# A change to a kernel

A Trainium2 kernel in Tile. Each change is traced through the code before it is run; then its result is given, and at the end why.

## The inputs

From the reference program:

~~~python
D_MODEL = 1024
BATCH = 1
SEQ = 1024
DEPTH = 2
GRID_W = 64
CTX_LEN = 256
N_HEADS_A = 4
DH_A = 64
DV_A = 2 * DH_A
WIDTH_A = N_HEADS_A * DV_A
N_HEADS_B = 4
DK_B = 64
DV_B = 64
WIDTH_BK = N_HEADS_B * DK_B
WIDTH_B = N_HEADS_B * DV_B
FN_GROUPS = 4
FN_GROUP_DIM = 64
WIDTH_C = FN_GROUPS * FN_GROUP_DIM
MIX_WIDTH = WIDTH_A + WIDTH_B + WIDTH_C
PROJ_SIZES = (WIDTH_A, WIDTH_A, WIDTH_A, WIDTH_BK, WIDTH_BK, WIDTH_BK, WIDTH_B, WIDTH_B, WIDTH_C)
PROJ_WIDTH = 3 * WIDTH_A + 3 * WIDTH_BK + 2 * WIDTH_B + WIDTH_C
D_FF = 2816
CONV_W = 3
Q_BLOCK = 128
CHUNK = 64
ROPE_BASE = 10000.0
EPS = 1e-6
kernel_name = 'hybrid_diffattn_hgrn2_fnet_convffn_dit'
_drawn_inputs = setup_inputs
def setup_inputs(seed: int = 0) -> dict:
    key = jax.random.key(seed)
    ks = jax.random.split(key, 20)
    f32 = jnp.float32
    def nrm(k, shape, s):
        return s * jax.random.normal(k, shape, f32)
    return {
        'x': nrm(ks[0], (BATCH, SEQ, D_MODEL), 1.0),
        'c': nrm(ks[1], (BATCH, D_MODEL), 1.0),
        'ctx': nrm(ks[2], (BATCH, CTX_LEN, D_MODEL), 1.0),
        'c_ctx': nrm(ks[3], (D_MODEL,), 1.0),
        'w_ada': nrm(ks[4], (DEPTH, D_MODEL, 6 * D_MODEL), 0.5 * D_MODEL ** -0.5),
        'b_ada': nrm(ks[5], (DEPTH, 6 * D_MODEL), 0.02),
        'norm1_w': 1.0 + nrm(ks[6], (DEPTH, D_MODEL), 0.05),
        'norm2_w': 1.0 + nrm(ks[7], (DEPTH, D_MODEL), 0.05),
        'w_in': nrm(ks[8], (DEPTH, D_MODEL, PROJ_WIDTH), D_MODEL ** -0.5),
        'lam_qk': nrm(ks[9], (DEPTH, 4, DH_A), 0.1),
        'subln_w': 1.0 + nrm(ks[10], (DEPTH, DV_A), 0.05),
        'lb_param': nrm(ks[11], (DEPTH, 2, WIDTH_BK), 0.5),
        'hgrn_norm_w': 1.0 + nrm(ks[12], (DEPTH, DV_B), 0.05),
        'w_fnet': nrm(ks[13], (DEPTH, WIDTH_C, WIDTH_C), WIDTH_C ** -0.5),
        'w_out': nrm(ks[14], (DEPTH, MIX_WIDTH, D_MODEL), MIX_WIDTH ** -0.5),
        'w_up': nrm(ks[15], (DEPTH, D_MODEL, 2 * D_FF), D_MODEL ** -0.5),
        'conv_w': jnp.array([0.0, 1.0, 0.0], f32)[None, :, None] + nrm(ks[16], (DEPTH, CONV_W, 2 * D_FF), 0.2),
        'conv_b': nrm(ks[17], (DEPTH, 2 * D_FF), 0.02),
        'w_down': nrm(ks[18], (DEPTH, D_FF, D_MODEL), D_FF ** -0.5),
        'final_norm_w': 1.0 + nrm(ks[19], (D_MODEL,), 0.05),
    }
def setup_inputs(seed=0):
    import zlib
    import numpy as np
    out = dict(_drawn_inputs(seed))
    spreads = {}
    factors = {'norm1_w': 2.907,
     'lam_qk': 8.0,
     'subln_w': 4.249,
     'hgrn_norm_w': 8.0,
     'conv_b': 6.539,
     'norm2_w': 4.65}
    for name, (base, spread) in spreads.items():
        noise = np.random.default_rng([zlib.crc32(name.encode()), seed]).standard_normal(out[name].shape)
        drawn = base * np.exp(spread * noise) if base else spread * noise
        out[name] = __import__('jax').numpy.asarray(drawn.astype(out[name].dtype))
    for name, factor in factors.items():
        out[name] = (out[name] * factor).astype(out[name].dtype)
    return out
~~~

## The kernel

This version passes the check below. Parts that the changes do not touch are left out, as marked.

~~~python
import math
from contextlib import ExitStack
import concourse.bass as bass
import concourse.tile as tile
from concourse import mybir
from concourse._compat import with_exitstack
F32 = mybir.dt.float32
BF16 = mybir.dt.bfloat16
F32R = mybir.dt.float32r
AF = mybir.ActivationFunctionType
ALU = mybir.AluOpType
AX = mybir.AxisListType
PSUM = bass.MemoryType.PSUM
P = 128
D = 1024
KD = D // P
CTX = 256
LAT = 1024
T = CTX + LAT
DEPTH = 2
NH = 4
# ... lines 22 to 24 left out
SG = 256
# ... lines 26 to 28 left out
DFF = 2816
NF = DFF // P
EPS = 1e-6
LAT_CH = [(256, 512), (768, 512)]
CTX_CH = [(0, 256)]
# ... lines 34 to 49 left out
W_TILES = [*range(8), *range(12, 18), *range(20, 24)]
WT = {n: i for i, n in enumerate(W_TILES)}
# ... lines 52 to 57 left out
def backbone(ctx: ExitStack, tc: tile.TileContext, xt, cvec, wada, wada0, win, winv, wout, wup, wdown, wfn,
             small, lam4, cst, rope, dft, chm, out, dbg=None):
    nc = tc.nc
    V, S, G, PE, DMA = nc.vector, nc.scalar, nc.gpsimd, nc.tensor, nc.sync
    cp = ctx.enter_context(tc.tile_pool(name="const", bufs=1))
    wp = ctx.enter_context(tc.tile_pool(name="w", bufs=3))
    dp = ctx.enter_context(tc.tile_pool(name="dram", bufs=1, space=bass.MemoryType.DRAM))
    cs = cp.tile([P, NCST], F32, name="cs")
    sm = cp.tile([P, NSM], F32, name="sm")
    DMA.dma_start(out=sm, in_=small)
    DMA.dma_start(out=cs, in_=cst)
# ... lines 69 to 77 left out
    pj = [dp.tile([NH, 2, P, T], F32, name=f"pj{l}") for l in range(DEPTH)]
    gd = [dp.tile([2, P, T], F32, name=f"gd{l}") for l in range(DEPTH)]
    ud = [dp.tile([2, P, T], F32, name=f"ud{l}") for l in range(DEPTH)]
# ... lines 81 to 95 left out
    def load_w(src, n=1024):
        raw = wp.tile([P, 1024], F32, tag="wr", bufs=2, name="wr")
        DMA.dma_start(out=raw[:, :n], in_=src)
        hi = wp.tile([P, 1024], F32R, tag="wh", name="wh")
        S.copy(out=hi[:, :n], in_=raw[:, :n])
        lo = wp.tile([P, 1024], F32R, tag="wl", bufs=2, name="wl")
        G.tensor_tensor(out=lo[:, :n], in0=raw[:, :n], in1=hi[:, :n], op=ALU.subtract)
# ... lines 103 to 109 left out
    def ada_tiles(fp, l, s, tiles, cb, eng_of, junks):
        for n in tiles:
            raw = fp.tile([P, D], F32, tag="adaw", bufs=3, name="adaw")
            DMA.dma_start(out=raw, in_=wada[l, n])
            for si in s:
                acc = mod[l][si][:, n:n + 1]
                if eng_of() is V:
                    V.scalar_tensor_tensor(out=junks[0], in0=raw, scalar=1.0, in1=cb[si], op0=ALU.mult, op1=ALU.mult, accum_out=acc)
                else:
                    G.tensor_tensor(out=junks[1], in0=raw, in1=cb[si], op=ALU.mult)
                    S.activation(out=junks[1], in_=junks[1], func=AF.Copy, accum_out=acc)
    silus = []
    def ada_start(pool, psp, wpools):
        cb = []
        for s in range(2):
            t = pool.tile([P, D], F32, tag=f"cb{s}", bufs=1, name="cb")
# ... lines 126 to 136 left out
        ws, raws = [], []
# ... lines 138 to 148 left out
        for i in range(4):
            n0 = i * 2
# ... lines 151 to 169 left out
            o = SM["b_ada", 0] + n0
            for s in range(2):
                V.tensor_tensor(out=mod[0][s][:, n0:n0 + 2], in0=tp[:, :, s], in1=sm[:, o:o + 2], op=ALU.add)
                mod_bias(0, s, 8 + n0, 10 + n0)
                mod_scale(0, s, 0, n0, n0 + 2)
        yield
    def ada_quarters(pool, l, s, tiles, cqs, raws):
        part = pool.tile([P, len(s), 4, len(tiles)], F32, tag=f"part{len(s)}{len(tiles)}", bufs=1, name="part")
        for q in range(4):
            for si in s:
                DMA.dma_start(out=cqs[si], in_=csd[si, q * 256:(q + 1) * 256].partition_broadcast(P))
            for i, n in enumerate(tiles):
                raw = raws[i % len(raws)]
                DMA.dma_start(out=raw, in_=wada[l, n, :, q * 256:(q + 1) * 256])
                after = yield
                for si in s:
                    junk = pool.tile([P, 256], BF16, tag="adaj", bufs=1, name="adaj")
                    with tc.issue_after(after):
                        V.scalar_tensor_tensor(out=junk, in0=raw, scalar=1.0, in1=cqs[si], op0=ALU.mult, op1=ALU.mult,
                                               accum_out=part[:, si, q, i:i + 1])
        n0, n1 = tiles[0], tiles[-1] + 1
        for si in s:
            m = mod[l][si][:, n0:n1]
            V.tensor_tensor(out=m, in0=part[:, si, 0], in1=part[:, si, 1], op=ALU.add)
# ... lines 194 to 216 stand in the diff
                V.tensor_tensor(out=m, in0=m, in1=part[:, si, q], op=ALU.add)
            mod_bias(l, si, n0, n1)
    def load_c(places):
        for s, t in enumerate(places):
            DMA.dma_start(out=t, in_=csd[s].partition_broadcast(P))
        return places
    def mod_bias(l, s, n0, n1):
        o = SM["b_ada", l]
        V.tensor_tensor(out=mod[l][s][:, n0:n1], in0=mod[l][s][:, n0:n1], in1=sm[:, o + n0:o + n1], op=ALU.add)
    def mod_scale(l, s, which, k0=0, k1=KD):
        o = SM["n1" if which == 0 else "n2", l]
        part = 1 if which == 0 else 4
        V.scalar_tensor_tensor(out=scl[l][s][:, which * 8 + k0:which * 8 + k1], in0=mod[l][s][:, part * 8 + k0:part * 8 + k1],
                               scalar=1.0, in1=sm[:, o + k0:o + k1], op0=ALU.add, op1=ALU.mult)
    def ranges(with_ctx):
        return [(256, 1024, 0)] + ([(0, 256, 1)] if with_ctx else [])
    class Rstd:
        def __init__(self, acc, tmp):
            self.acc, self.tmp, self.seen, self.more = acc, tmp, set(), {}
        def add(self, x, t0, n, eng=None):
            r = slice(t0, t0 + n)
            if t0 in self.seen:
                sq = self.tmp(n)
                S.activation(out=sq[:, :n], in_=x[:, r], func=AF.Square)
                if eng is PE:
                    self.more.setdefault(t0, []).append(sq)
                    return
                (eng or V).tensor_tensor(out=self.acc[:, r], in0=self.acc[:, r], in1=sq[:, :n], op=ALU.add)
# ... lines 245 to 254 left out
    def four(name, side):
        es = ExitStack()
        return es, [es.enter_context(tc.tile_pool(name=f"{name}{i}", bufs=1, side=side)) for i in range(4)]
    def htiles(hps):
        return [tuple(hps[k // 2].tile([P, T], F32R, tag=f"{t}{k}", name=t) for t in ("hh", "hl")) for k in range(KD)]
    def modulated(xs, rs, l, which, chunks, tmp, hs, ks=range(KD), even=0):
# ... lines 261 to 275 left out
    def spill(ep, dst):
        def f(ps, t0, n):
            st = ep.tile([P, 512], F32, tag="st", name="st")
            S.copy(out=st[:, :n], in_=ps)
            DMA.dma_start(out=dst[:, t0:t0 + n], in_=st[:, :n])
        return f
# ... lines 282 to 286 left out
    def opening(l, hs, ep, pops, ws, steps):
        nts = OPEN
        acc, done = {}, {}
        for ks, chunks in steps:
            for t0, n in chunks:
                for k in ks:
                    for (nt, isq), w in zip(nts, ws):
                        if isq and l == DEPTH - 1 and t0 < CTX:
                            continue
                        key = nt, t0
                        if key not in acc:
                            acc[key], done[key] = pops[t0 >= CTX].tile([P, 512], F32, tag="o", name="o"), 0
                        for a, b in terms3([(w, k * P, hs[k])]):
                            PE.matmul(acc[key][:, :n], lhsT=a, rhs=b[:, t0:t0 + n], start=(done[key] == 0), stop=(done[key] == 3 * KD - 1))
                            done[key] += 1
                for nt, isq in nts:
                    if done.get((nt, t0)) == 3 * KD:
                        spill(ep, pj[l][0, isq])(acc[nt, t0][:, :n], t0, n)
    def mixers(l, hs, hpool, epool, ep, hside, oside):
        last = l == DEPTH - 1
# ... lines 307 to 320 stand in the diff
                    for k in range(4):
                        for wi, hi in ((0, 0), (0, 1), (1, 0)):
                            terms.append((wi, hs[i * 4 + k][hi], w[wi][:, k * 256:(k + 1) * 256]))
                terms.sort(key=lambda x: x[0])
                for i in range(0, T // P, 2):
                    ps = psg.tile([P, 2, 256], F32, tag="g", name="gv")
                    for z in range(2):
                        for m, (_, a, b) in enumerate(terms):
                            PE.matmul(ps[:, z, :], lhsT=a[:, (i + z) * P:(i + z + 1) * P], rhs=b, start=(m == 0), stop=(m == len(terms) - 1))
# ... lines 330 to 352 stand in the diff
                rps = [rpool.__enter__()]
                zls = {}
                def ztiles(i):
# ... lines 356 to 360 left out
                def late(h):
# ... lines 362 to 365 left out
                    W, nb = (512, 2)
                    for isq in range(2):
                        for t0, n in ([] if isq and last else CTX_CH) + [(CTX + a, W) for a in range(0, LAT, W)]:
                            cs_ = slice(t0, t0 + n)
                            raw = rpp.tile([P, W], F32, tag="raw", bufs=nb, name="raw")
                            DMA.dma_start(out=raw[:, :n], in_=pj[l][h, isq, :, cs_])
                            lw = rpp.tile([P, W], F32R, tag="lw", bufs=nb, name="lw")
                            if t0 >= CTX:
                                rot = lw.bitcast(F32)
                                for b in range(4):
                                    DMA.dma_start(out=rot[b * 32:b * 32 + 32, :], in_=pj[l][h, isq, (b ^ 1) * 32:(b ^ 1) * 32 + 32, cs_])
                                for a in range(0, W, 512):
                                    r = slice(a, a + 512)
                                    rp = rpp.tile([P, 2, 512], F32, tag="rp", name="rp")
                                    DMA.dma_start(out=rp, in_=rope[isq, :, :, t0 - CTX + a:t0 - CTX + a + 512])
# ... lines 381 to 395 left out
                with tc.tile_pool(name=f"fnet{l}", bufs=1, side=oside) as fp:
# ... lines 397 to 412 left out
        with tc.tile_pool(name=f"att{l}", bufs=2, side=hside) as ap, tc.tile_pool(name=f"psa{l}", bufs=2, space=PSUM) as pst, \
                tc.tile_pool(name=f"psb{l}", bufs=2, space=PSUM) as ptt, \
                tc.tile_pool(name=f"ropes{l}", bufs=1, side=hside) as rp:
# ... lines 416 to 426 left out
        G.tensor_scalar(out=mp[:, 0, :n], in0=x[:, :n], scalar1=1.0, scalar2=None, op0=ALU.mult)
        G.tensor_tensor(out=mp[:, 1, :n], in0=x[:, :n], in1=mp[:, 0, :n], op=ALU.subtract)
        DMA.dma_start(out=mgd[l][k, :, :, t0:t0 + n].rearrange("i p t -> p i t"), in_=mp[:, :, :n].bitcast(F32))
# ... lines 430 to 432 left out
        V.scalar_tensor_tensor(out=mp[:, 1, :n], in0=ps[:, :n], scalar=scale, in1=mp[:, 0, :n], op0=ALU.mult, op1=ALU.subtract)
        DMA.dma_start(out=mgd[l][k, :, :, t0:t0 + n].rearrange("i p t -> p i t"), in_=mp[:, :, :n].bitcast(F32))
# ... lines 435 to 438 left out
    def wout_all(l, xs, ms, psp, pcp, xsrc, norm, ada, over, before_last):
        last = l == DEPTH - 1
        lo = 256 if last else 0
        late = None
        for ds in [[0, 1]] + [[d] for d in range(2, KD - 2)] + [[KD - 2, KD - 1]]:
# ... lines 444 to 453 left out
            for t0, n in ctx_ + LAT_CH if end else LAT_CH + ctx_:
                r = slice(t0, t0 + n)
                for d, w in zip(ds, ws):
                    ps = psp.tile([P, 512], F32, tag="s", name="gl") if t0 else pcp.tile([P, 256], F32, tag="gc", bufs=2, name="gc")
                    for i, (a, b) in enumerate(terms3([(w, k * P, m) for k, m in ms[:-1]]) + terms3([(w, k * P, m) for k, m in ms[-1:]])):
                        with tc.issue_after(over.ins):
                            PE.matmul(ps[:, :n], lhsT=a, rhs=b[:, r], start=(i == 0), stop=(i == 3 * KD - 1))
                    V.scalar_tensor_tensor(out=xs[d][:, r], in0=ps[:, :n], scalar=modcol(l, 0 if t0 else 1, 2, d), in1=xs[d][:, r],
                                           op0=ALU.mult, op1=ALU.add)
                    DMA.dma_start(out=xmd[l][d, :, r], in_=xs[d][:, r])
                    if late:
                        norm.finish(psp.tile([P, 512], F32, tag="s", name="ss"), *late)
                        yield late
                        late = None
                    norm.add(xs[d], t0, n)
                if end:
                    late = (t0, n)
            for _ in ds[:-1] or ds:
                next(ada, None)
        norm.finish(psp.tile([P, 512], F32, tag="s", name="ss"), *late)
        yield late
    def logsig(gp, ps, n, want_m):
        w = gp.tile([P, 512], F32, tag="w", bufs=2, name="w")
        S.activation(out=w[:, :n], in_=ps, func=AF.Abs)
        S.activation(out=w[:, :n], in_=w[:, :n], func=AF.Exp, scale=-1.0)
        S.activation(out=w[:, :n], in_=w[:, :n], func=AF.Ln, bias=one_t)
        g = gp.tile([P, 512], F32, tag="g", bufs=2, name="g")
        V.scalar_tensor_tensor(out=g[:, :n], in0=ps, scalar=0.0, in1=w[:, :n], op0=ALU.min, op1=ALU.subtract)
# ... lines 482 to 488 stand in the diff
        uw = gp.tile([P, 2, T], F32, tag="uw", name="uw")
        tb = gp.tile([P, 2, NCK], F32, tag="tb", name="tb")
        q = gp.tile([P, T], F32, tag="q", name="q")
        vt = gp.tile([P, T // P, P], F32, tag="vt", name="vt")
        ds = gp.tile([P, 2, NCK, CH], F32, tag="ds", name="ds")
        def zev(d):
            def f(ps, t0, n):
                g, m = logsig(gp, ps, n, True)
                if last:
# ... lines 498 to 511 left out
                if d == 1:
                    V.tensor_tensor(out=uw[:, 1, t0:t0 + n], in0=uw[:, 1, t0:t0 + n], in1=g[:, :n], op=ALU.subtract)
# ... lines 514 to 516 left out
        def gev(ps, t0, n):
            g, _ = logsig(gp, ps, n, False)
# ... lines 519 to 532 left out
            kt = gp.tile([P, 2, SG], F32, tag="A", bufs=2, name="kt")
# ... lines 534 to 562 left out
        for i in range(1, NCK - 1):
            for d in range(2):
                c, c1 = orders[d][i], orders[d][i - 1]
                V.scalar_tensor_tensor(out=ds[:, d, c, :], in0=ds[:, d, c1, :], scalar=dec[:, d, c:c + 1], in1=ds[:, d, c, :],
                                       op0=ALU.mult, op1=ALU.add)
        before = [{orders[d][i]: orders[d][i - 1] for i in range(1, NCK)} for d in range(2)]
        for t0, n in segs(qch):
            g0, ng, c0, nk = t0 // P, n // P, t0 // CH, n // CH
            e2 = gp.tile([P, 2, SG], F32, tag="A", bufs=2, name="e2")
# ... lines 572 to 580 left out
            for lev in range(NLEV):
                A = gp.tile([P, SG], F32, tag=f"LA{lev}", bufs=1, name="LA")
                if lev < NLEV - 1:
# ... lines 584 to 586 left out
                    E = gp.tile([P, 2, SG], F32, tag="E", bufs=2, name="E")
# ... lines 588 to 620 left out
            for g in range(ng):
                for j in range(2):
                    a0 = (2 * g + j) * CH
                    c = c0 + 2 * g + j
                    for i in range(2):
                        for h in range(2):
                            todo = [d for d in range(2) if c in before[d]]
                            if i < len(todo):
                                d, r = todo[i], halves[h]
                                PE.matmul(ops[h][r, a0:a0 + CH], lhsT=ds[r, d, before[d][c], :], rhs=qp[r, d, a0:a0 + CH],
# ... lines 631 to 641 left out
            sq = gp.tile([P, SG], F32, tag="sq", bufs=1, name="sq")
            S.activation(out=sq[:, :n], in_=o[:, :n], func=AF.Square)
            ss = psx.tile([P, 512], F32, tag="x", name="ss")
            PE.matmul(ss[:, :n], lhsT=bdiag, rhs=sq[:, :n], start=True, stop=True)
            S.activation(out=sq[:, :n], in_=ss[:, :n], func=AF.Ln, scale=1.0 / 64, bias=eps_t)
            S.activation(out=sq[:, :n], in_=sq[:, :n], func=AF.Exp, scale=-0.5)
            hw = SM["hg", l]
            gt = gp.tile([P, SG], F32, tag="gt", bufs=1, name="gt")
            DMA.dma_start(out=gt[:, :n], in_=gd[l][p, :, t0:t0 + n])
# ... lines 651 to 658 stand in the diff
        cm = fp.tile([P, 2, 2, P], F32, name="cm")
        DMA.dma_start(out=cm, in_=chm)
        for t0, L, s in ranges(with_ctx):
            H, Q = L // 2, L // 4
# ... lines 663 to 671 left out
            for i in range(2):
                u = fp.tile([P, L], F32, tag=f"u{s}", name="u")
                DMA.dma_start(out=u[:, :L], in_=ud[l][i, :, t0:t0 + L])
# ... lines 675 to 679 left out
                V.tensor_tensor(out=uo[:, 1:H], in0=f, in1=b, op=ALU.subtract)
                V.memset(uo[:, 0:H + 1:H], 0.0)
                fa = fp.tile([P, 4, Q], F32, tag=f"fa{s}", name="fa")
                for a, (t, op) in enumerate(((ue, ALU.add), (ue, ALU.subtract), (uo, ALU.subtract), (uo, ALU.add))):
# ... lines 684 to 691 left out
                u2 = fp.tile([P, 3], F32, tag="u2", bufs=2, name="u2")
# ... lines 693 to 725 left out
    def attention(l, ap, zs, more, pst, ptt):
        last = l == DEPTH - 1
# ... lines 728 to 793 left out
        def turn_(i, b):
            w = keep[i]
            if b == 0:
                w["at"] = ap.tile([P, 10, P], F32, tag="at", name="at")
# ... lines 798 to 804 left out
        def product(i):
            h, qs = work[i]
            w, hd = keep[i], heads[h]
            m, a = len(qs), qs[0]
            op = ptt.tile([P, 2, P], F32, tag="t", name="op")
            nb = w["nk"] // P
            for k in range(m):
                for j in range(nb):
                    heads["mm"] = PE.matmul(op[:, k, :], lhsT=w["at"][:, k * nb + j, :], rhs=hd["vt"][:, j, :], start=(j == 0), stop=(j == nb - 1))
            V.tensor_copy(out=hd["oh"][:, a:a + m, :], in_=op[:, :m, :])
            for qt in qs:
                jk = ap.tile([P, P], F32, tag="jk", name="jk")
                S.activation(out=jk, in_=hd["oh"][:, qt, :], func=AF.Square, accum_out=hd["st"][:, 2, qt:qt + 1])
# ... lines 818 to 854 left out
    class Blocks:
        def __init__(self, l, xs, rs, hs, db):
            self.l, self.xs, self.rs, self.hs, self.db = l, xs, rs, hs, db
            self.B11 = [tuple(h[:, H0] for h in hs[k]) for k in range(4)]
            self.B21 = [tuple(h[:, H0] for h in hs[4 + k]) for k in range(4)]
            self.B22 = [tuple(h[:, H1] for h in hs[4 + k]) for k in range(4)]
# ... lines 861 to 873 left out
        def add(self, chunk):
            t0, n = chunk
            l, xs, r = self.l, self.xs, slice(t0, t0 + n)
# ... lines 877 to 906 left out
            for k in range(4):
                if k % 2:
                    V.tensor_tensor(out=b21[k], in0=b21[k], in1=b11[k], op=ALU.subtract)
                else:
                    V.scalar_tensor_tensor(out=b21[k], in0=b21[k], scalar=b2[k], in1=b11[k], op0=ALU.add, op1=ALU.subtract)
                self.parts(b22[k], b2[k], *self.B22[k])
        def split(self, eng, x, to):
            S.copy(out=to[0], in_=x)
            eng.tensor_tensor(out=to[1], in0=x, in1=to[0], op=ALU.subtract)
        def fourth(self, pool):
            self.T4 = [tuple(pool.tile([P, 512], F32R, tag=f"t4{k}{i}", name="t4") for i in range(2)) for k in range(4)]
            for k in range(4):
                self.split(G, self.xs[4 + k][:, H0], self.T4[k])
    def prep_act(l, hs, raw, f, late=None):
        last = l == DEPTH - 1
        DMA.dma_start(out=raw[:, 256 if last else 0:], in_=actd[l][f, :, 256 if last else 0:])
        ah, al = hs[f % KD]
        def some(r):
            S.copy(out=ah[:, r], in_=raw[:, r])
            G.tensor_tensor(out=al[:, r], in0=raw[:, r], in1=ah[:, r], op=ALU.subtract)
        if late is None:
            some(slice(256 if last else 0, T))
        else:
            some(slice(256, T))
            if not last:
                late.append(lambda: some(slice(0, 256)))
        return ah, al
    def phase_up(l, blocks, psp, pcp, fp, nrm, q, p1, cvs, rest):
        last = l == DEPTH - 1
# ... lines 936 to 942 stand in the diff
        def fill(after, n):
            for _ in range(n):
                try:
# ... lines 946 to 956 stand in the diff
        def product(ps, w, c, ops, first):
            todo = [(w[i], k, ops[k][j]) for i, k, j in [(0, k, j) for k in range(4) for j in range(2)] + [(1, k, 0) for k in range(4)]]
            for i, (a, k, b) in enumerate(todo):
                PE.matmul(ps, lhsT=a[:, c + k * P:c + (k + 1) * P], rhs=b, start=(first and i == 0), stop=(i == len(todo) - 1), skip_group_check=True)
        def context(w):
            if last:
                return None
            ps = pcp.tile([P, 256], F32, tag="gc", bufs=2, name="gc")
            for h in range(2):
                product(ps, w, h * 512, [tuple(x[:, 0:256] for x in hs[h * 4 + k]) for k in range(4)], h == 0)
# ... lines 967 to 992 stand in the diff
            w = split(q)
            j.B = bank("pB")
            def p6():
                product(j.E, w, 0, blocks.T2, False)
                S.copy(out=u1[:, q2], in_=j.E)
            def p5():
                product(j.B, w, 512, blocks.T1, True)
                S.copy(out=u2[:, q2], in_=j.B)
            for x in (p5, p6) if j.f == 0 else (p6, p5):
                x()
# ... lines 1003 to 1009 stand in the diff
            w = split(j.r2, q2 if last and j.f else slice(0, 1024))
            if j.f == 0:
                j.D = bank("pD")
                for h, ops in enumerate((blocks.B11, blocks.B21)):
                    product(j.D, w, h * 512, ops, h == 0)
                S.copy(out=u2[:, q1], in_=j.D)
            j.c2 = context(w)
            if j.f:
                product(j.E, w, 512, blocks.T4, False)
                S.copy(out=u2[:, q1], in_=j.E)
# ... lines 1020 to 1023 left out
        def conv(nt, u, c):
            cv = nextcv()
            tap = [sm[:, cw + nt * 3 + j:cw + nt * 3 + j + 1] for j in range(3)]
            for src, t0, n in ([] if last else [(c, 0, 256)]) + [(u, 256, 1024)]:
                S.activation(out=cv[:, t0:t0 + n], in_=src, func=AF.Identity, scale=tap[1], bias=sm[:, cb + nt:cb + nt + 1])
                V.scalar_tensor_tensor(out=cv[:, t0 + 1:t0 + n], in0=src[:, 0:n - 1], scalar=tap[0], in1=cv[:, t0 + 1:t0 + n], op0=ALU.mult, op1=ALU.add)
                done = V.scalar_tensor_tensor(out=cv[:, t0:t0 + n - 1], in0=src[:, 1:n], scalar=tap[2], in1=cv[:, t0:t0 + n - 1], op0=ALU.mult, op1=ALU.add)
# ... lines 1031 to 1059 stand in the diff
            if f == NF - 1:
# ... lines 1061 to 1070 stand in the diff
        lo = 256 if last else 0
        def fill(after, n):
            for _ in range(n):
                try:
                    rest.send(after.ins)
                except StopIteration:
                    pass
        def down(fs):
            ws = [(load_w(wdown[l, f]), a) for f, a in fs]
            for d in range(KD):
                terms = terms3([(w, d * P, act) for w, act in ws])
                for t0, n in LAT_CH + ([] if last else CTX_CH):
                    r = slice(t0, t0 + n)
                    ps = psp.tile([P, 512], F32, tag="s", name="gl") if t0 else pcp.tile([P, 256], F32, tag="gc", bufs=2, name="gc")
                    for j, (a, b) in enumerate(terms):
# ... lines 1086 to 1092 stand in the diff
            chunks = LAT_CH[:1] + [(768, 256), (1024, 256)] if last else LAT_CH + CTX_CH
            for ci, (t0, n) in enumerate(chunks):
                r = slice(t0, t0 + n)
                step = 4 if ci == 0 else 1
                for d0 in range(0, KD, step):
                    dd = range(d0, min(KD, d0 + step))
# ... lines 1099 to 1103 left out
                    for d in dd:
                        V.scalar_tensor_tensor(out=xs[d][:, r], in0=pss[d], scalar=modcol(l, 0 if t0 else 1, 5, d), in1=xs[d][:, r],
                                               op0=ALU.mult, op1=ALU.add)
                        norm.add(xs[d], t0, n, G if ci < 2 and d % 2 == 0 else PE if t0 == 1024 and d > 3 else V)
                        if before and d == (3 if n == 512 else 6):
                            norm.finish(psp.tile([P, 512], F32, tag="s", name="ss"), *before)
                before = (t0, n)
            return before
        for d in range(KD):
            DMA.dma_start(out=xs[d][:, lo:], in_=xmd[l][d, :, lo:])
        def prep(f):
            return f, prep_act(l, hs, cvs[f % len(cvs)], f)
        todo = list(enumerate(acts)) + [prep(f) for f in (2, 3)]
        for f in range(0, NF - 2, 2):
            down(todo[:2])
            todo = todo[2:]
            todo += [prep(f_) for f_ in range(f + 4, min(f + 6, NF))]
        for _ in rest:
# ... lines 1122 to 1125 left out
    def eng():
        turn[0] += 1
        return G if turn[0] % 3 == 1 else V
    xpool = tc.tile_pool(name="x0", bufs=1, side="right")
    xp = xpool.__enter__()
    xs = [xp.tile([P, T], F32, tag=f"x{k}", name="xs") for k in range(KD)]
    prepool = tc.tile_pool(name="pre0", bufs=1, side="right")
    pre = prepool.__enter__()
    n1 = tc.tile_pool(name="n1", bufs=1, side="right")
# ... lines 1135 to 1166 left out
    epool = tc.tile_pool(name="stage0", bufs=2, side="left")
    ep = epool.__enter__()
    def steps0():
        there = {LAT_CH[0]: 0}
        for k in range(0, KD, 2):
            late = {2: LAT_CH[1], 4: CTX_CH[0]}.get(k)
# ... lines 1173 to 1184 left out
    if True:
        lq = ntmp().rearrange("p (l i d) -> p l i d", l=DEPTH, d=DH)
        DMA.dma_start(out=lq, in_=lam4)
        lt = ntmp()[:, :256].rearrange("p (l i d) -> p l i d", l=DEPTH, d=DH)
        V.tensor_tensor(out=lt, in0=lq[:, :, 0:4:2, :], in1=lq[:, :, 1:4:2, :], op=ALU.mult)
        ls = pre.tile([P, DEPTH, 2], F32, tag="ls", name="ls")
        V.tensor_reduce(out=ls, in_=lt, axis=AX.X, op=ALU.add)
# ... lines 1192 to 1195 left out
        for l in range(DEPTH):
            li = 0.8 - 0.6 * math.exp(-0.3 * l)
            V.tensor_tensor(out=nlam[:, l:l + 1], in0=ls[:, l, 1:2], in1=ls[:, l, 0:1], op=ALU.subtract)
# ... lines 1199 to 1202 left out
        V.tensor_tensor(out=lw[:, 0, :], in0=x0, in1=x1, op=ALU.max)
        V.tensor_tensor(out=lw[:, 1, :], in0=x0, in1=lw[:, 0, :], op=ALU.subtract)
        V.tensor_tensor(out=lw[:, 2, :], in0=x1, in1=lw[:, 0, :], op=ALU.subtract)
# ... lines 1206 to 1210 left out
        V.tensor_tensor(out=lx[:, 0, :], in0=lx[:, 1, :], in1=lx[:, 2, :], op=ALU.add)
        S.activation(out=lx[:, 0, :], in_=lx[:, 0, :], func=AF.Ln)
        V.tensor_tensor(out=lbt[:, 0, :], in0=lw[:, 2, :], in1=lx[:, 0, :], op=ALU.subtract)
        V.tensor_tensor(out=lbt[:, 1, :], in0=lw[:, 1, :], in1=lx[:, 0, :], op=ALU.subtract)
# ... lines 1215 to 1230 stand in the diff
        cqs = [pool.tile([P, 256], F32, tag=f"cq{i}", name="cq") for i in range(2)]
        raws = [pool.tile([P, 256], F32, tag=f"adaq{i}", name="adaq") for i in range(2)]
        yield from ada_quarters(pool, 0, (0, 1), range(40, 48), cqs, raws)
# ... lines 1234 to 1241 stand in the diff
        last = l == DEPTH - 1
        src = [xt[k] for k in range(KD)] if l == 0 else [xsd[k] for k in range(KD)]
        hside, oside = ("left", "right")[::1 - 2 * (l % 2)]
        ms, mpools, over = mixers(l, hs, hpool, epool, ep, hside, oside)
        held = []
        def pool(name, side, bufs=1):
            held.append(tc.tile_pool(name=f"{name}{l}", bufs=bufs, side=side))
            return held[-1].__enter__()
        def close():
            held.pop().__exit__(None, None, None)
        nrm = pool("nrm", hside)
        base = len(held)
        pspool = tc.tile_pool(name=f"psbc{l}", bufs=8 if last else 6, space=PSUM)
        psp = pspool.__enter__()
        pcpool = tc.tile_pool(name=f"psc{l}", bufs=2, space=PSUM)
        pcp = pcpool.__enter__() if not last else None
        acc = nrm.tile([P, T], F32, name="acc")
        q = nrm.tile([P, 1024], F32, name="q")
        p1 = nrm.tile([P, 512], F32, name="p1")
# ... lines 1261 to 1264 left out
                return squares[n][-1]
            return Rstd(acc, tmp)
        norm = norm_of()
        hs = [m for _, m in ms]
# ... lines 1269 to 1278 stand in the diff
            blocks.room(place.__enter__())
        mark("wout")
        for chunk in wout_all(l, xs, ms, psp, pcp, src, norm, ada, over, before_last):
            mark(f"norm2_{l}")
            blocks.add(chunk)
            mark("wout")
        xa.__exit__(None, None, None)
        fourth = tc.tile_pool(name=f"t4{l}", bufs=1, side=hside)
        blocks.fourth(fourth.__enter__())
# ... lines 1288 to 1290 left out
        mark(f"ffn_{l}")
        cvs = [fp.tile([P, T], F32, name=f"cv{i}") for i in range(2)] + [acc]
        rest = none(None) if last else ada_rest(fp)
        acts = phase_up(l, blocks, psp, pcp, fp, nrm, q, p1, cvs, rest)
# ... lines 1295 to 1301 stand in the diff
            p_.__exit__(None, None, None)
        tp_ = pool("tmp", hside)
        def ftmp():
            return tp_.tile([P, T], F32, tag="t", bufs=3, name="t")
        if not last:
# ... lines 1307 to 1309 left out
            for k in range(KD):
                DMA.dma_start(out=xsd[k][:, CTX:], in_=xs[k][:, CTX:])
            hpool, hps = four(f"h{l + 1}", oside)
            hs = htiles(hps)
            epool = tc.tile_pool(name=f"stage{l + 1}", bufs=2, side=oside)
            ep = epool.__enter__()
            modulated(xs, rs, l + 1, 0, LAT_CH, ftmp, hs)
            pspool, pops, ps0 = open_psum(l + 1)
            def steps():
                mark("open1")
                yield range(KD), LAT_CH[:1]
                norm.finish(ps0.tile([P, 512], F32, tag="a", bufs=2, name="ss"), *late)
                mark("norm1_1")
                modulated(xs, rs, l + 1, 0, [late], ftmp, hs)
                mark("open1")
                yield range(KD), LAT_CH[1:]
                yield range(KD), [late]
            opening(l + 1, hs, ep, pops, [load_w(win[l + 1, nt]) for nt, _ in OPEN], steps())
# ... lines 1328 to 1374 left out
    for si, L in enumerate((LAT, CTX)):
# ... lines 1376 to 1383 left out
    for si, L in enumerate((LAT, CTX)):
# ... lines 1385 to 1387 left out
def _layout(np, i):
    A = np.ascontiguousarray
# ... lines 1390 to 1444 left out
~~~

## The check

Each version is built for the chip and then run in the instruction-level simulator with its race detector on. The run must end, and the outputs must be finite and agree with the reference within bounds. A version can fail by a data race, a semaphore race, a deadlock, NaN or inf, wrong values, a read of memory that it has not written, or a refusal by the build. The simulator fills memory that was never written with NaN and refuses most reads of bytes that still belong to an earlier tile. Tile gives a tile its slot at its first write; tiles of one tag take their slots in the order in which the code first writes them, while other ready work may be reordered; a deadlock over slots is found when the kernel is built.

## Change 1, to the kernel above

~~~diff
--- before.py
+++ after.py
@@ -194,23 +194,23 @@
             for q in (2, 3):
                 V.tensor_tensor(out=m, in0=m, in1=part[:, si, q], op=ALU.add)
             mod_bias(l, si, n0, n1)
-    def ada_halves(pool, l, tiles):
+    def ada_halves(pool, l, conds, tiles):
         part = pool.tile([P, 2, 4, len(tiles)], F32, tag="part", name="part")
         for q in range(4):
             cb = pool.tile([P, 2, 256], F32, tag="kts", bufs=2, name="cq")
-            for si in range(2):
+            for si in conds:
                 DMA.dma_start(out=cb[:, si, :], in_=csd[si, q * 256:(q + 1) * 256].partition_broadcast(P))
             for i in range(0, len(tiles), 2):
                 raw = pool.tile([P, 2, 256], F32, tag="kts", bufs=2, name="adaq")
                 DMA.dma_start(out=raw, in_=wada[l, tiles[i]:tiles[i] + 2, :, q * 256:(q + 1) * 256].rearrange("i p k -> p i k"))
                 for j in range(2):
-                    for si in range(2):
+                    for si in conds:
                         junk = pool.tile([P, NLEV, CH], F32, tag="mk", bufs=2, name="adaj")[:, 0:4, :]
                         V.scalar_tensor_tensor(out=junk.rearrange("p l t -> p (l t)"), in0=raw[:, j, :], scalar=1.0, in1=cb[:, si, :], op0=ALU.mult, op1=ALU.mult,
                                                accum_out=part[:, si, q, i + j:i + j + 1])
                 yield
         n0, n1 = tiles[0], tiles[-1] + 1
-        for si in range(2):
+        for si in conds:
             m = mod[l][si][:, n0:n1]
             V.tensor_tensor(out=m, in0=part[:, si, 0], in1=part[:, si, 1], op=ALU.add)
             for q in (2, 3):
@@ -307,14 +307,16 @@
         both = LAT_CH + CTX_CH
         qch = LAT_CH if last else both
         with tc.tile_pool(name=f"psx{l}", bufs=3, space=PSUM) as psx, tc.tile_pool(name=f"psg{l}", bufs=3, space=PSUM) as psg:
-            def gemm(nt, chunks, evac):
+            def gemm(nt, chunks, evac, also=()):
                 w = load_w(win[l, nt])
                 for t0, n in chunks:
                     ps = psg.tile([P, 512], F32, tag="g", name="g")
                     for i, (a, b) in enumerate(terms3([(w, k * P, hs[k]) for k in range(KD)])):
                         PE.matmul(ps[:, :n], lhsT=a, rhs=b[:, t0:t0 + n], start=(i == 0), stop=(i == 3 * KD - 1))
                     evac(ps[:, :n], t0, n)
-            def gemm_v(j):
+                    for _ in also:
+                        break
+            def gemm_v(j, also=()):
                 ws = [load_w(winv[l, j, i]) for i in range(2)]
                 terms = []
                 for i, w in enumerate(ws):
@@ -330,23 +332,27 @@
                     st = ep.tile([P, 2, 256], F32, tag="st", name="st")
                     S.copy(out=st, in_=ps)
                     DMA.dma_start(out=vd[l][j, i * P:(i + 2) * P, :].rearrange("(g p) v -> p g v", p=P), in_=st)
-            def head(h):
-                gemm(4 + h, both, spill(ep, pj[l][h, 0]))
-                gemm(h, qch, spill(ep, pj[l][h, 1]))
+                    for _ in also:
+                        break
+            def head(h, also=()):
+                gemm(4 + h, both, spill(ep, pj[l][h, 0]), also)
+                gemm(h, qch, spill(ep, pj[l][h, 1]), also)
             if True:
                 with tc.tile_pool(name=f"hgrn{l}", bufs=1, side=oside) as gp:
                     mark("hgrn0")
-                    ada = ada_halves(gp, 0, range(16, 24)) if l == 0 else none(gp)
-                    hgrn_pair(l, 0, gp, psx, gemm, gemm_v, both, qch, ada)
+                    ada = ada_halves(gp, l, (0, 1) if l == 0 else (0,), range(16, 24))
+                    hgrn_pair(l, 0, gp, psx, gemm, gemm_v, both, qch)
                     mark("fill0")
-                    head(1)
+                    head(1, ada)
                     for i in range(2):
-                        gemm(WT[22 + i], qch, spill(ep, ud[l][i]))
+                        gemm(WT[22 + i], qch, spill(ep, ud[l][i]), ada)
                     mark("hgrn1")
-                    hgrn_pair(l, 1, gp, psx, gemm, gemm_v, both, qch, ada)
+                    hgrn_pair(l, 1, gp, psx, gemm, gemm_v, both, qch)
                     mark("fill1")
-                    gemm_v(0)
-                    head(2)
+                    gemm_v(0, ada)
+                    head(2, ada)
+                    for _ in ada:
+                        pass
                 zpools = [tc.tile_pool(name=f"za{l}", bufs=1, side=oside)]
                 zps = [zpools[0].__enter__()]
                 rpool = tc.tile_pool(name=f"rope{l}", bufs=1, side=oside)
@@ -482,7 +488,7 @@
         if want_m:
             V.scalar_tensor_tensor(out=w[:, :n], in0=ps, scalar=0.0, in1=w[:, :n], op0=ALU.max, op1=ALU.add)
         return g, w
-    def hgrn_pair(l, p, gp, psx, gemm, gemm_v, both, qch, ada):
+    def hgrn_pair(l, p, gp, psx, gemm, gemm_v, both, qch):
         last = l == DEPTH - 1
         NCK = T // CH
         kk = gp.tile([P, 2, T], F32, tag="kk", name="kk")
@@ -651,8 +657,6 @@
             V.scalar_tensor_tensor(out=o[:, :n], in0=o[:, :n], scalar=sm[:, hw:hw + 1], in1=gt[:, :n], op0=ALU.mult, op1=ALU.mult)
             V.tensor_tensor(out=o[:, :n], in0=o[:, :n], in1=sq[:, :n], op=ALU.mult)
             merge_out(l, 4 + p, t0, n, o, gp, SG)
-            for _ in range(2):
-                next(ada, None)
     def fnet(l, fp, psx, with_ctx):
         wf = fp.tile([P, 2, 256], F32, name="wf")
         DMA.dma_start(out=wf, in_=wfn[l])
@@ -936,7 +940,6 @@
         lo = 256 if last else 0
         cw, cb = SM["cw", l], SM["cb", l]
         hs = blocks.hs
-        W = V if last else G
         next(rest, None)
         u1, u2 = (fp.tile([P, 1024], F32, name=t) for t in ("u1", "u2"))
         q1, q2 = slice(0, 512), slice(512, 1024)
@@ -946,11 +949,13 @@
                     rest.send(after.ins)
                 except StopIteration:
                     pass
+        turn_w = [0]
         def split(x, r=slice(0, 1024)):
+            turn_w[0] += 1
             h = wp.tile([P, 1024], F32R, tag="wh", name="wh")
-            w = wp.tile([P, 1024], F32R, tag="wl", bufs=2, name="wl")
+            w = nrm.tile([P, 1024], F32R, tag="wl2", bufs=1, name="wl") if turn_w[0] % 3 == 0 else wp.tile([P, 1024], F32R, tag="wl", bufs=2, name="wl")
             S.copy(out=h[:, r], in_=x[:, r])
-            G.tensor_tensor(out=w[:, r], in0=x[:, r], in1=h[:, r], op=ALU.subtract)
+            V.tensor_tensor(out=w[:, r], in0=x[:, r], in1=h[:, r], op=ALU.subtract)
             return h, w
         def bank(name):
             return psp.tile([P, 512], F32, tag="s", name=name)
@@ -967,26 +972,29 @@
             return ps
         class Job:
             pass
+        def load(j):
+            j.r2 = nrm.tile([P, 1024], F32, tag="wr2", bufs=2 if last else 1, name="wr2")
+            DMA.dma_start(out=j.r2, in_=wup[l, NF + j.f])
         def begin(f):
             j = Job()
             j.f = f
             j.r1 = wp.tile([P, 1024], F32, tag="wr", bufs=2, name="wr")
-            j.r2 = nrm.tile([P, 1024], F32, tag="wr2", bufs=2, name="wr2")
             DMA.dma_start(out=j.r1, in_=wup[l, f])
-            DMA.dma_start(out=j.r2, in_=wup[l, NF + f])
-            w = split(j.r1)
-            j.E, j.A = bank("pE"), bank("pA")
-            product(j.E, w, 0, blocks.B11, True)
+            j.w1 = split(j.r1)
+            j.E = bank("pE")
+            product(j.E, j.w1, 0, blocks.B11, True)
             S.copy(out=p1, in_=j.E)
-            product(j.A, w, 512, blocks.B21, True)
-            j.c1 = context(w)
             return j
+        def more(j):
+            j.A = bank("pA")
+            product(j.A, j.w1, 512, blocks.B21, True)
+            j.c1 = context(j.w1)
         def sums(j):
             a11, a12, a21, a22 = j.r1[:, q1], j.r1[:, q2], j.r2[:, q1], j.r2[:, q2]
-            W.tensor_tensor(out=q[:, q2], in0=a21, in1=a22, op=ALU.add)
-            W.tensor_tensor(out=q[:, q1], in0=q[:, q2], in1=a11, op=ALU.subtract)
-            W.tensor_tensor(out=a11, in0=a11, in1=a21, op=ALU.subtract)
-            W.tensor_tensor(out=a12, in0=a12, in1=q[:, q1], op=ALU.subtract)
+            V.tensor_tensor(out=q[:, q2], in0=a21, in1=a22, op=ALU.add)
+            V.tensor_tensor(out=q[:, q1], in0=q[:, q2], in1=a11, op=ALU.subtract)
+            V.tensor_tensor(out=a11, in0=a11, in1=a21, op=ALU.subtract)
+            V.tensor_tensor(out=a12, in0=a12, in1=q[:, q1], op=ALU.subtract)
         def first(j):
             V.tensor_tensor(out=u1[:, q1], in0=j.A, in1=p1, op=ALU.add)
         def second(j):
@@ -1003,7 +1011,7 @@
         def third(j):
             w = split(j.r1)
             product(j.E, w, 0, blocks.T3, False)
-            fill(V.tensor_tensor(out=u2[:, q2], in0=j.E, in1=u2[:, q2], op=ALU.add), 1)
+            V.tensor_tensor(out=u2[:, q2], in0=j.E, in1=u2[:, q2], op=ALU.add)
             product(j.B, w, 512, blocks.B22, False)
             fill(V.tensor_tensor(out=u1[:, q2], in0=j.B, in1=u1[:, q2], op=ALU.add), 1)
         def fourth(j):
@@ -1031,29 +1039,40 @@
             return cv, done
         def gate(j):
             j.g, done = conv(j.f, u1, j.c1)
-            fill(done, 2)
+            fill(done, 1)
         def close(j):
             v, done = conv(NF + j.f, u2, j.c2)
-            fill(done, 2)
+            fill(done, 1)
             silu = S.activation(out=j.g[:, lo:], in_=j.g[:, lo:], func=AF.Silu)
             if j.f == NF - 1:
                 with tc.issue_after(silu.ins):
                     S.preload_act_table_set("natural_log_exp_and_others")
-            V.tensor_tensor(out=v[:, lo:], in0=j.g[:, lo:], in1=v[:, lo:], op=ALU.mult)
+            G.tensor_tensor(out=v[:, lo:], in0=j.g[:, lo:], in1=v[:, lo:], op=ALU.mult)
             DMA.dma_start(out=actd[l][j.f, :, lo:], in_=v[:, lo:])
         j = begin(0)
+        load(j)
+        more(j)
         first(j)
         fourth(j)
         sums(j)
-        ahead = begin(1) if last else None
+        ahead = None
+        if last:
+            ahead = begin(1)
+            load(ahead)
+            more(ahead)
         second(j)
         third(j)
         gate(j)
-        close(j)
-        acts, late = [], []
+        late = []
         for f in range(1, NF):
-            j = ahead or begin(f)
+            before, j = j, ahead or begin(f)
+            if f > 1:
+                fourth(before)
+            if not ahead:
+                load(j)
+                more(j)
             ahead = None
+            close(before)
             first(j)
             sums(j)
             second(j)
@@ -1061,10 +1080,10 @@
                 acts = [prep_act(l, hs, nextcv(), i, late) for i in range(2)]
             third(j)
             gate(j)
-            fourth(j)
-            for some in late:
-                some()
-            close(j)
+        fourth(j)
+        for some in late:
+            some()
+        close(j)
         return acts
     def phase_down(l, xs, hs, psp, pcp, cvs, norm_of, acts, rest):
         last = l == DEPTH - 1
@@ -1086,7 +1105,7 @@
                         PE.matmul(ps[:, :n], lhsT=a, rhs=b[:, r], start=(j == 0), stop=(j == len(terms) - 1))
                     done = V.scalar_tensor_tensor(out=xs[d][:, r], in0=ps[:, :n], scalar=modcol(l, 0 if t0 else 1, 5, d), in1=xs[d][:, r],
                                                   op0=ALU.mult, op1=ALU.add)
-                fill(done, 2)
+                fill(done, d % 2)
         def down_last(fs, norm):
             ws = [(load_w(wdown[l, f]), a) for f, a in fs]
             before = None
@@ -1215,16 +1234,17 @@
         V.tensor_tensor(out=lbt[:, 2, :], in0=x0, in1=x1, op=ALU.subtract)
     for p_ in (n1, pspool, prepool, xpool):
         p_.__exit__(None, None, None)
-    def ada0(pool):
-        cb = load_c([pool.tile([P, D], F32, tag=f"cb{i}", name="cb") for i in range(2)])
+    def ada_wout(pool, l):
+        cond = (0, 1) if l == 0 else (0,)
+        cb = load_c([pool.tile([P, D], F32, tag=f"cb{i}", name="cb") for i in cond])
         junks = [pool.tile([P, D], F32, tag=f"junk{i}", name="junk") for i in range(2)]
         n0 = 24
-        for n1 in (28, 31, 34, 37, 40):
-            ada_tiles(pool, 0, (0, 1), range(n0, n1), cb, eng, junks)
-            for s in range(2):
-                mod_bias(0, s, n0, n1)
+        for n1 in (28, 31, 34, 37, 40) if l == 0 else (29, 34, 40, 44, 48):
+            ada_tiles(pool, l, cond, range(n0, n1), cb, eng, junks)
+            for s in cond:
+                mod_bias(l, s, n0, n1)
                 if n1 == 40:
-                    mod_scale(0, s, 1)
+                    mod_scale(l, s, 1)
             n0 = n1
             yield
     def ada_rest(pool):
@@ -1234,8 +1254,15 @@
         yield from ada_quarters(pool, 1, (0, 1), range(0, 16), cqs, raws)
         for s in range(2):
             mod_scale(1, s, 0)
-        yield from ada_quarters(pool, 1, (0,), range(16, 48), cqs, raws)
-        mod_scale(1, 0, 1)
+    class Latents:
+        def __init__(self, t):
+            self.t = t
+        def __getitem__(self, at):
+            p, r = at
+            return self.t[p, r.start - CTX:(r.stop or T) - CTX]
+    def columns(pool, tag, latents):
+        t = pool.tile([P, LAT if latents else T], F32, tag=tag, name="xs")
+        return Latents(t) if latents else t
     def none(pool):
         return (x for x in ())
     for l in range(DEPTH):
@@ -1269,10 +1296,10 @@
         place = tc.tile_pool(name=f"xt{l}", bufs=1, side=hside)
         xb, xa = (tc.tile_pool(name=f"x{n}{l}", bufs=1, side=oside) for n in "ba")
         xbp, xap = xb.__enter__(), xa.__enter__()
-        xs = [(xap if k < 4 else xbp).tile([P, T], F32, tag=f"x{k}", name="xs") for k in range(KD)]
+        xs = [columns((xap if k < 4 else xbp), f"x{k}", last) for k in range(KD)]
         blocks = Blocks(l, xs, norm.acc, hs, nrm.tile([P, 4], F32, tag="db", name="db"))
         mark("ada")
-        ada = ada0(pool("ada", hside)) if l == 0 else none(None)
+        ada = ada_wout(pool("ada", hside), l)
         def before_last():
             while len(held) > base:
                 close()
@@ -1295,7 +1322,7 @@
         fourth.__exit__(None, None, None)
         place.__exit__(None, None, None)
         xp = pool(f"x{l + 1}_", hside)
-        xs = [xp.tile([P, T], F32, tag=f"x{k}", name="xs") for k in range(KD)]
+        xs = [columns(xp, f"x{k}", last) for k in range(KD)]
         late, norm = phase_down(l, xs, hs, psp, pcp, cvs, norm_of, acts, rest)
         rs = norm.acc
         for p_ in (fpool, *mpools):
~~~

### Trace

1. The diff, hunk by hunk.
   - `ada_halves` takes `conds`. Tags `part`, `kts` (bufs 2) and `mk` stay.
   - `gemm`, `gemm_v` and `head` take `also` and advance it once per chunk. Layer 1 now runs `ada_halves` for tiles 16 to 23 with `(0,)`, and the remainder is drained before pool `hgrn{l}` closes.
   - `hgrn_pair` loses `ada` and its two `next(ada, None)`.
   - `phase_up`: `W` goes; every third `split` uses `wl2` in `nrm`; the subtract moves from G to V; `wr2` has 1 buffer in layer 0 and 2 in layer 1; `begin` is divided into `begin`, `load`, `more`; `sums` uses V.
   - `third`, `gate`, `close` each lose one fill; `close` multiplies on G; `fourth` and `close` move into the next trip.
   - `down` fills `d % 2` times.
   - `ada0` becomes `ada_wout(pool, l)`; `ada_rest` loses tiles 16 to 47 of layer 1.
   - `Latents` and `columns` narrow `xs` to 1024 columns in layer 1.

2. Does `break` in `for _ in also: break` destroy the generator? The name `ada` in `mixers` still refers to it, so it only suspends, and `()` gives no trip. The 8 tiles give 4 pairs × 4 quarters = 16 yields. Layer 0 takes 6 in `head(1)`, 6 in the two `gemm` calls, then 5 in `gemm_v`, so it ends there. Layer 1 takes 3+2, then 2×2 = 9 before pair 1. The rest follows in `gemm_v(0, ada)`, `head(2, ada)` and `for _ in ada: pass`, all inside the pool.

3. Slots of `kts`. After 9 yields in layer 1, quarter 2 has done one pair, so its `cb` is live through the whole of `hgrn_pair(l, 1, ...)` and holds one of two slots. Can pair 1 get by on the other? Its `kts` lines are left out. The old call pattern gives evidence: five 256-column segments in pair 0 advanced layer 0 by 10, which is quarter 2 after two pairs, with `cb` live across the first half of pair 1, and that built. The old advances in pair 0's segment loop also held `cb` over segments. The same two situations arise now, so one slot sufficed there. In layer 0 the 12 advances end quarter 2, and no `cb` is live at pair 1. No deadlock follows from the printed lines.

4. Who writes `mod[1][0]`? Columns 0 to 15 come from `ada_rest`, 16 to 23 (part 2, read by `modcol(l, ..., 2, d)`) from `ada_halves` before `wout_all`, 24 to 47 from `ada_wout`. Condition 1 beyond column 15 would be read only for a context chunk; `down` adds none when `last`. `ctx_` is set on a line left out, but the narrowed need matches the old `ada_quarters(pool, 1, (0,), range(16, 48), ...)`, which never wrote condition 1 either.

5. Is `ada_wout` finished before its pool closes? `wout_all` has groups [0,1],[2],[3],[4],[5],[6,7], each advancing once (`ds[:-1] or ds`). Five advances precede the last group. Layer 1 boundaries (29, 34, 40, 44, 48) give exactly five pieces; `mod_scale` fires at 40, when columns 32 to 39 are complete. The `blocks.add` calls follow in the last group. A sixth `next` only ends the generator. `before_last` releases the pool; its call site is left out.

6. Fill counts: is `rest` exhausted before `for _ in rest`, where `after` would be None? Yields are now 4×8 + 4×16 = 96. Printed fills: `third` 1, `gate` 1, `close` 1, over 22 tiles = 66; `down` has 4 odd `d` in each of 10 calls = 40. The sum 106 reaches the 96 sends needed after the first `next`. Tiles 40 to 47 of layer 0 need 32 and are complete within the 66, before `modcol(l, ..., 5, d)` in `down`. In layer 1 `next(rest, None)` ends the empty generator first, so `send` raises `StopIteration`, which is caught.

7. `phase_up` in layer 0, first trips. Trip 0: E0, p1, r2_0, A0, c1_0, `first`, `fourth` (D0, c2_0), `sums`, `second`, `third`, `gate` frees c1_0. Trip 1: `begin(1)` makes E1; `load` takes the single `wr2`, whose last reads were `fourth(0)` and `sums(0)`; `more` takes c1_0's `gc` slot while c2_0 is live; `close(0)` frees c2_0 and reads `u2` before `second(1)` writes it.
   Trip 2: `begin(2)` makes E2 and rewrites `p1`, whose reader `first(1)` is past. `fourth(1)` uses E1, still a live tile in another bank, reads r2_1 and makes c2_1 in the free `gc` slot. Only then does `load(2)` reuse `wr2`. `more(2)` takes the other `gc` slot. `close(1)` then reads `u2`. No slot waits for something issued later.

8. Does holding `j.w1` across `fourth(before)` exhaust the weights? Live pairs are w1 of f and the one of `fourth(f-1)`: two of three `wh`, at most two of two `wl`, fewer when one is `wl2`. `third(f-1)`'s pair is freed by matmuls already issued on PE. A third `split` comes only after `more`, so this closes.
   With `q2 if last and j.f` only half of a tile is written; `product(j.E, w, 512, ...)` reads columns 512 to 1023 and `context` returns None in layer 1.

9. PSUM in tag `s`: layer 0 holds E(f-1), E(f), A(f) at most, then E, B, well below 6. Layer 1 with `ahead`: E0, A0, D0, E1, A1, B0 is 6 of 8. E accumulates over `begin`, `second`, `third`, `fourth` with `start` only on the first product. The Trainium skill's PSUM page says a `first_mm` clears bits in its own bank and quadrants; E(f) starts in another bank, so E(f-1) keeps its sum.

10. Last trip, f=21. `fourth(20)` and `more(21)` run before the two `prep_act` overwrite `hs[0]` and `hs[1]` columns 256 onward. `third` reads T3 and `B22` (from `hs[4+k]`), and `fourth(21)` reads T4 and context columns 0 to 255. The `late` closures overwrite those columns after it. Rotation over three `cvs`: if g20 is slot 0, v20 is 1, prep0 is 2, prep1 is 0, g21 is 1, v21 is 2. v21 overwrites prep0's raw only after `some()`. `acts` is bound under `if f == NF - 1`.

11. Engine legality. `close` on G multiplies two SBUF tiles, no PSUM operand. `split` on V takes SBUF at partition 0 for both inputs, one quadrant, so the Vector page's hang clause does not apply. `W` has no printed reader left; four lines after `fourth` are left out.

12. `Latents`: `[:, 256:]` maps to 0:1024, (256,512) to 0:512, (768,512) to 512:1024, (1024,256) to 768:1024. All printed accesses have a start of at least 256. A bare `xs[k]` or a slice without start would fail, but such uses could only be on omitted lines.

13. Space. Layer 1 in `wout`: `ada` is 4+8+12 = 24 KiB against layer 0's 28, `xs` is 32 against 40, and `nrm` is 4 KiB above layer 0. In sum it is 8 KiB below layer 0 in these parts. Layer 0's `nrm` is unchanged: one `wr2` less, one `wl2` more. In the layer 1 feed-forward part `nrm` grows 4 KiB, where layer 0 carries `cq`, `adaq` at 4 KiB and more. The hgrn pool of layer 1 gains 256 bytes for `part`. A full total cannot be formed.

14. Weighing. No fault is found. The riskiest new access is `fourth(before)` reading `j.r2` and E(f-1) after `begin(f)`; it is closed by `load(j)` standing after `fourth(before)` and by a separate `bank("pE")`. Remaining risk lies in omitted uses of `xs` and in space. The forecast is a pass.

Verdict before the run: it passes the check (chance of passing: 80 in 100).

### Result

The version passed the check. It also gave the right result on a Trainium2 chip.

## Why change 1 passed

A near version read memory that it had not written, or went out of bounds:

~~~text
RuntimeError: Attempt to read data for sbuf tensor mod1_0_89 (id: 12) accessed memory that's uninitialized
~~~

From that version to this one (the hunks that bear on the fault; one other is left out):

~~~diff
--- before.py
+++ after.py
@@ -308,5 +308,5 @@
         qch = LAT_CH if last else both
         with tc.tile_pool(name=f"psx{l}", bufs=3, space=PSUM) as psx, tc.tile_pool(name=f"psg{l}", bufs=3, space=PSUM) as psg:
-            def gemm(nt, chunks, evac):
+            def gemm(nt, chunks, evac, also=()):
                 w = load_w(win[l, nt])
                 for t0, n in chunks:
@@ -315,5 +315,7 @@
                         PE.matmul(ps[:, :n], lhsT=a, rhs=b[:, t0:t0 + n], start=(i == 0), stop=(i == 3 * KD - 1))
                     evac(ps[:, :n], t0, n)
-            def gemm_v(j):
+                    for _ in also:
+                        break
+            def gemm_v(j, also=()):
                 ws = [load_w(winv[l, j, i]) for i in range(2)]
                 terms = []
@@ -331,21 +333,25 @@
                     S.copy(out=st, in_=ps)
                     DMA.dma_start(out=vd[l][j, i * P:(i + 2) * P, :].rearrange("(g p) v -> p g v", p=P), in_=st)
-            def head(h):
-                gemm(4 + h, both, spill(ep, pj[l][h, 0]))
-                gemm(h, qch, spill(ep, pj[l][h, 1]))
+                    for _ in also:
+                        break
+            def head(h, also=()):
+                gemm(4 + h, both, spill(ep, pj[l][h, 0]), also)
+                gemm(h, qch, spill(ep, pj[l][h, 1]), also)
             if True:
                 with tc.tile_pool(name=f"hgrn{l}", bufs=1, side=oside) as gp:
                     mark("hgrn0")
                     ada = ada_halves(gp, l, (0, 1) if l == 0 else (0,), range(16, 24))
-                    hgrn_pair(l, 0, gp, psx, gemm, gemm_v, both, qch, ada)
+                    hgrn_pair(l, 0, gp, psx, gemm, gemm_v, both, qch)
                     mark("fill0")
-                    head(1)
+                    head(1, ada)
                     for i in range(2):
-                        gemm(WT[22 + i], qch, spill(ep, ud[l][i]))
+                        gemm(WT[22 + i], qch, spill(ep, ud[l][i]), ada)
                     mark("hgrn1")
-                    hgrn_pair(l, 1, gp, psx, gemm, gemm_v, both, qch, ada)
+                    hgrn_pair(l, 1, gp, psx, gemm, gemm_v, both, qch)
                     mark("fill1")
-                    gemm_v(0)
-                    head(2)
+                    gemm_v(0, ada)
+                    head(2, ada)
+                    for _ in ada:
+                        pass
                 zpools = [tc.tile_pool(name=f"za{l}", bufs=1, side=oside)]
                 zps = [zpools[0].__enter__()]
@@ -652,6 +658,4 @@
             V.tensor_tensor(out=o[:, :n], in0=o[:, :n], in1=sq[:, :n], op=ALU.mult)
             merge_out(l, 4 + p, t0, n, o, gp, SG)
-            for _ in range(2):
-                next(ada, None)
     def fnet(l, fp, psx, with_ctx):
         wf = fp.tile([P, 2, 256], F32, name="wf")
~~~

The fragile place is the end of `ada_halves`. Only the code after its loops writes `mod[l][si][:, n0:n1]`, here columns 16 to 23, so 16 yields need a 17th advance.

The near version advanced it with `for _ in range(2): next(ada, None)` once per segment in `hgrn_pair`. Layer 0 has five 256-column segments, so two pairs give 20 advances, enough. Layer 1 has `qch = LAT_CH`, four segments, so 16 advances: the generator stops at its last yield, and the sums and `mod_bias` are never issued. The message names `mod1_0`, layer 1 condition 0. The likely reader is `modcol(l, 0 if t0 else 1, 2, d)` in `wout_all`; the message does not name it.

This version takes 5 advances in `head(1, ada)` and 4 in the two `gemm` calls of layer 1, then 5 in `gemm_v(0, ada)`. The 17th falls in `head(2, ada)`, and `for _ in ada:` would drain any remainder before the pool closes. Layer 0 ends at the fifth advance of `gemm_v`.

The kernel before the change used `none(gp)` in layer 1 and wrote those columns from `ada_rest`. The rule, that generator code after the last yield runs only on one more advance, comes from the code; the message shows its effect.

The trace in hindsight. The forecast was right. Step 2 decided it: it counted 16 yields and 9 advances before layer 1's second pair, and followed the rest to `for _ in ada: pass`. Step 4 named `wout_all` as the reader of columns 16 to 23. The final weighing put `fourth(before)` first instead, and did not name the unfinished generator as a danger.



Step 3 inferred from the old call pattern that one `kts` slot is enough for the second pair, its lines being left out; the pass settles that. The pass also settles the doubts about unseen uses of `xs` in steps 12 and 14, the `ctx_` guard in step 4, the unseen call of `before_last` in step 5, an unseen reader of `W` in step 11, and the unformed space total in step 13.

To carry over. When work is spread through a generator whose results are written after its last yield, count advances against yields plus one for each layer, with that layer's own chunk list, and look for a drain before the first reader.
